# A change to a kernel

A Trainium2 kernel in raw Bass. Each change is traced through the code before it is run; then its result is given, and at the end why.

## The inputs

From the reference program:

~~~python
D_MODEL = 1024
BATCH = 1
SEQ = 512
DEPTH = 1
CTX_LEN = 256
GRID_W = 64
HEAD_DIM = 128
N_Q_HEADS = D_MODEL // HEAD_DIM
N_KV_HEADS = N_Q_HEADS // 4
GQA_GROUP = N_Q_HEADS // N_KV_HEADS
ROPE_AXIS_DIM = HEAD_DIM // 2
ROPE_THETA = 10000.0
Q_BLOCK = 128
CONV_DIM = D_MODEL
CONV_WIDTH = 31
PEER_HEADS = 8
PEER_N_KEYS = 128
PEER_EXPERTS = PEER_N_KEYS * PEER_N_KEYS
PEER_TOPK = 16
PEER_KEY_DIM = 256
PEER_HALF = PEER_KEY_DIM // 2
PEER_CHUNK = 128
N_MOD = 6
EPS = 1e-6
Q_W = N_Q_HEADS * HEAD_DIM
KV_W = N_KV_HEADS * HEAD_DIM
IN_SPLITS = (Q_W, Q_W + KV_W, Q_W + 2 * KV_W, Q_W + 2 * KV_W + 2 * CONV_DIM, Q_W + 2 * KV_W + 2 * CONV_DIM + D_MODEL)
IN_W = IN_SPLITS[-1] + D_MODEL
HEAD_DIM_2 = 64
MOBA_HEADS = D_MODEL // 128
MOBA_WIDTH = MOBA_HEADS * HEAD_DIM_2
DIFF_HEADS = D_MODEL // 256
DIFF_QK_WIDTH = DIFF_HEADS * 2 * HEAD_DIM_2
DIFF_VDIM = 2 * HEAD_DIM_2
DIFF_WIDTH = DIFF_HEADS * DIFF_VDIM
MIX_WIDTH = MOBA_WIDTH + DIFF_WIDTH
MOBA_BLOCK = 256
def setup_inputs(seed=0):
    out = dict(first_inputs(seed))
    for name, value in second_inputs(seed + 1).items():
        if name != "x":
            out[name + "_2"] = value
    return out
def setup_inputs(seed=0):
    import zlib
    import numpy as np
    out = dict(_drawn_inputs(seed))
    spreads = {}
    factors = {'ctx': 4.842,
     'b_mod': 3.986,
     'norm1_g': 3.053,
     'q_norm_g': 8.0,
     'k_norm_g': 8.0,
     'conv_b': 8.0,
     'conv_ln_g': 2.921,
     'conv_ln_b': 8.0,
     'norm_g_2': 4.241,
     'moba_q_norm_2': 8.0,
     'moba_k_norm_2': 8.0,
     'diff_q_norm_2': 7.897,
     'diff_k_norm_2': 8.0,
     'lambda_q1_2': 4.359,
     'lambda_k1_2': 3.419,
     'lambda_q2_2': 3.068,
     'lambda_k2_2': 8.0,
     'diff_subln_2': 24.776}
    for name, (base, spread) in spreads.items():
        noise = np.random.default_rng([zlib.crc32(name.encode()), seed]).standard_normal(out[name].shape)
        drawn = base * np.exp(spread * noise) if base else spread * noise
        out[name] = __import__('jax').numpy.asarray(drawn.astype(out[name].dtype))
    for name, factor in factors.items():
        out[name] = (out[name] * factor).astype(out[name].dtype)
    return out
~~~

## The kernel

This version passes the check below. Parts that the changes do not touch are left out, as marked.

~~~python
from collections import namedtuple
from contextlib import ExitStack
import numpy as np
import concourse.bass as bass
from concourse import mybir
F32 = mybir.dt.float32
F32R = mybir.dt.float32r
U32 = mybir.dt.uint32
ALU = mybir.AluOpType
ACT = mybir.ActivationFunctionType
AX = mybir.AxisListType.X
T = 512
# ... lines 13 to 19 left out
NG = 32
NPARK = 16
NT = 384
# ... lines 23 to 29 left out
for _name, _n in (("bmod", 48), ("n1", 8), ("n2", 8), ("convb", 8), ("lng", 8),
                  ("lnb", 8), ("ng2", 8), ("mqg", 1), ("mkg", 1), ("dqg", 1), ("dkg", 1),
                  ("taps", 31 * 8)):
    VEC[_name] = (_at, _n)
    _at += _n
# ... lines 35 to 37 left out
for _name, _n in (("qg", 128), ("kg", 128), ("subln", 128),
                  ("lq1", 64), ("lk1", 64), ("lq2", 64), ("lk2", 64)):
    ROW[_name] = (_at, _n)
    _at += _n
# ... lines 42 to 50 left out
def stream_plan():
# ... lines 52 to 55 left out
    for i, w in enumerate(("w_ao", "w_co", "w_o", "w_pq")):
# ... lines 57 to 59 left out
    p += [("u", j) for j in range(4 * NPARK)]
    for m in range(NPARK):
        for w, g in (("u", NPARK + m), ("v", m), ("v", NPARK + m)):
# ... lines 63 to 67 left out
CH = {key: n for n, key in enumerate(PLAN)}
RING = {}
for _n, _key in enumerate(PLAN):
    if _key[0] != "w_mod":
        RING[_n] = len(RING)
BY_RING = list(RING)
V_ORDER = [g for m in range(NPARK) for g in (m, NPARK + m)]
GATHERED = [0]
for _m in range(NPARK):
    for _n in range(12):
# ... lines 78 to 83 stand in the diff
        3: [4, 5, 6, 7], 7: [4, 5, 6, 7]}
FILL = {0: [("proj", 4, 0)], 1: [("proj", 4, 1)], 2: [("proj", 4, 2)], 3: [("q2", 4)],
        4: [("proj", 5, 0, 2, 0)], 5: [("proj", 5, 1, 2, 1)], 6: [("proj", 5, 2, 2, 2)], 7: [("norm", 2)],
        8: [("turn", 2, 0), ("turn", 2, 1), ("turn", 2, 2), ("turn", 2, 3), ("q2", 5)],
        9: [("proj", 6, 0, 3, 0)], 10: [("proj", 6, 1, 3, 1)], 11: [("proj", 6, 2, 3, 2)], 12: [("norm", 3)],
        13: [("turn", 3, 0), ("turn", 3, 1), ("turn", 3, 2), ("turn", 3, 3)], 14: [("v2", 6)],
# ... lines 90 to 109 left out
def psum_plan():
    uses, n_full, n_free = {}, [0] * 8, [0] * 8
    def use(tag, b, reads=1, fulls=1):
        need = n_free[b]
        n_full[b] += fulls
        n_free[b] += reads
        uses[tag] = Use(b, n_full[b], need, n_free[b])
# ... lines 117 to 119 left out
        for tb in range(4):
# ... lines 121 to 125 left out
    for n, key in enumerate(EARLY):
# ... lines 127 to 135 left out
    for n, job in enumerate(attention_jobs()):
# ... lines 137 to 153 left out
    for tb in range(4):
        for i in range(2):
            use(("x1", tb, i), 4 + (2 * tb + i) % 4)
    for k in range(8):
        use(("h2", k), k % 4)
# ... lines 159 to 163 left out
    for j in range(4 * NPARK):
        use(("pk", j), 4 + j % 2)
    for tb in range(4):
# ... lines 167 to 170 left out
    for q in range(12):
        for t4 in range(8):
            use(("oh", q, t4), t4 % 4)
    for g in range(NPARK, NG):
        for j in range(4):
            use(("du", g, j), 6 + j % 2)
    for tb in range(3):
# ... lines 178 to 184 stand in the diff
        if g < 2:
            for blk in range(4):
                use(("tu", g, blk), PROJ[g][blk])
    n_ss = 0
    for step in SECOND:
        what, n = step[0], step[1]
# ... lines 191 to 210 left out
    for tb in range(4):
        use(("out", 1, tb), tb)
    return uses
USES = psum_plan()
def ring_plan():
    out, n_chunk = {}, 0
    def inner(n):
        nonlocal n_chunk
        n_chunk += 1
        out[n] = ("chunk", n_chunk)
    def last(key, tag):
        out[CH[key]] = (f"full{USES[tag].bank}", USES[tag].full)
    for n, key in enumerate(PLAN):
# ... lines 224 to 226 left out
        if w in ("w_qkv", "w_in2", "w_out2"):
            if key[2] < 3:
                inner(n)
            elif w == "w_qkv":
                last(key, ("v", 5) if i == 2 else ("q", i, 3))
            else:
                last(key, ("pj" if w == "w_in2" else "out", i, 3))
        elif w == "u":
            last(key, ("pk", i) if i < 4 * NPARK else ("du", i // 4, i % 4))
        elif w == "v":
            if i < 4 * NG - 1:
                inner(n)
            else:
                last(key, ("y2", 2, 1))
        elif w in ("w_ao", "w_co", "w_o"):
            last(key, (w[2:] if w != "w_o" else "wo", i))
        elif w == "w_pq":
            last(key, ("pq", i))
        elif key in EARLY:
            last(key, ("e", EARLY.index(key)))
    for n, job in enumerate(attention_jobs()):
        if job:
            last(job, ("j", n))
    return out
USED = ring_plan()
MODS = {n: i + 1 for i, n in enumerate(n for n, key in enumerate(PLAN) if key[0] == "w_mod")}
LATE = [CH["u", 52 + q] + 3 for q in range(12)]
DENSE = CH["u", 4 * NPARK]
LOW_DVE = set(LATE) | set(range(DENSE, DENSE + 12 * NPARK))
LOW = {}
_n = {"lo": 0, "lov": 0}
for _c in RING:
    _w = "lov" if _c in LOW_DVE else "lo"
    _n[_w] += 1
    LOW[_c] = (_w, _n[_w])
ROOTS = {name: n + 1 for n, name in enumerate(
    ["x", "ctx", "qn0", "qn1", "qn2", "kn", "qn3", "conv", "h20", "h21", "h22", "h23", "r1", "r2",
# ... lines 264 to 266 left out
SIGNALS = (
    "vecs", "ident", "iota", "rows", "cos", "sin", "ctx", "x", "crow", "crow1", "modw0", "modw1", "modw2", "modw3", "modw4", "modw5", "modw6", "modw7",
    "raw0", "raw1", "raw2", "raw3", "pkg0", "pkg1", "pkg2", "sga", "sgc", "x1", "keys", "pk0", "pk1", "pk2",
    "wd0", "wd1", "early_g0", "early_w0", "early_w1",
    "ga0", "ga1", "ga2", "ga3", "ga4", "ga5", "ga6", "wg0", "wg1", "gt0", "fin_g", "mrow", "out",
# ... lines 272 to 278 stand in the diff
    "wexp", "prodh", "pexp2", "sil", "tmh", "lam", "ltv", "sqd",
    "hcg", "hxg", "h2g", "h3g", "cRg", "ohA",
)
def build(nc, a, out):
    ctx = ExitStack()
    with ctx:
# ... lines 285 to 287 left out
        full = [s[f"full{i}"] for i in range(8)]
        free = [ctx.enter_context(nc.semaphore(f"s_free{i}")) for i in range(8)]
        bank = [ctx.enter_context(nc.psum_tensor(f"bank{i}", [128, 512], F32)) for i in range(8)]
        def at(name, kb, shape, dt=F32):
            return nc.alloc_sbuf_tensor_at(name, shape, dt, offset=BASE + int(kb * KB))
        FB = 136
        vecs = at("vecs", 0, [128, NVEC])
        mod = at("mod", 1.5, [128, 48, 2])
        ident = at("ident", 2, [128, 128])
# ... lines 297 to 305 left out
        XA, XB = (XAh, XAl), (XBh, XBl)
# ... lines 307 to 310 left out
        modw = [at(f"modw{i}", o, [128, 1024]) for i, o in enumerate(
# ... lines 312 to 329 left out
        pkg = [at(f"pkg{i}", FB + o, [128, 512]) for i, o in enumerate((58, 60, 34))]
        P1 = [at(f"P1_{i}", FB + o, [128, 768]) for i, o in enumerate((28, 31, 64))]
# ... lines 332 to 335 left out
        lu = [at(f"lu{i}", FB + 60 + 2 * i, [128, 512]) for i in range(4)]
        mu = at("mu", FB + 64, [128, 512])
        rsd = at("rsd", FB, [128, 512])
        x1 = at("x1", FB + 44, [128, 4, 1024])
        h2 = at("h2", FB + 28, [128, 4, 1024])
# ... lines 341 to 347 left out
        g2r = at("g2r", FB + 28, [128, 1024])
# ... lines 349 to 353 left out
        top = at("top", FB + 60, [128, 16, 16])
# ... lines 355 to 361 left out
        pk = [at(f"pk{i}", FB + o, [128, NT]) for i, o in enumerate((34, 42, 68))]
# ... lines 363 to 366 left out
        XGh, XGl = at("XGh", 104, [128, 8, NT], F32R), at("XGl", 116, [128, 8, NT], F32R)
        ohA = at("ohA", FB + 60, [128, NOH, 128])
        ohB = at("ohB", FB + 65.5, [128, NOH, 128])
        ga = [at(f"ga{i}", o, [128, 1024])
              for i, o in enumerate((FB + 60, FB + 64, FB + 32, FB + 36, FB + 40, 128, 132))]
        act0 = at("act0", FB + 71, [128, 128])
# ... lines 373 to 379 stand in the diff
        v2 = [at(f"v2_{i}", 104 + 8 * i, [128, 4, 512]) for i in range(2)]
        mixed = at("mixed", 120, [128, 4, 1024])
        mrow = at("mrow", FB + 60, [128, MROW])
        Pb = [at(f"Pb{i}", o, [128, 512]) for i, o in enumerate((FB + 62, FB + 64, FB + 66, FB + 68, 64, 66, 68, 70))]
        PT2 = [at("PT2_0", FB + 42, [128, 4, 128]), at("PT2_1", FB + 40, [128, 4, 128])]
# ... lines 385 to 390 left out
        ss3 = sml[:, 128:144]
        ss2 = sml[:, 144:176]
        lam = sml[:, 216:224]
        def vec(name, i=0, n=1):
            o = VEC[name][0] + i
            return vecs[:, o:o + n]
# ... lines 397 to 411 left out
        JOB = {n: CH[job] for n, job in enumerate(jobs) if job}
        GATES = [("e", 4 + m) for m in range(5)] + [("j", n) for n, job in enumerate(jobs) if job and job[0] == "w_g"]
        GATE_OF = {n: int(job[1]) for n, job in enumerate(jobs) if job and job[0] == "w_g"}
# ... lines 415 to 417 left out
        for cb in range(8):
            for part, key in enumerate((("w_u", 8 + cb), ("w_u", cb))):
                GLU[cb, part] = ("e", EARLY.index(key)) if cb < 2 else ("j", jobs.index(key))
        def sync_program(e):
# ... lines 422 to 475 left out
            e.dma_start(x1[:, :, :], a["x"].rearrange("(b p) d -> p b d", p=128)).then_inc(s["x1"], 16)
# ... lines 477 to 509 left out
            for m in range(NPARK):
                for j in range(4):
                    loads(CH["u", 4 * (NPARK + m) + j] + 4)
                for p in (2 * m + 2, 2 * m + 3):
                    if p < NG:
                        e.wait_ge(s["prod"], 4 * (p - 1))
                        load_weights(p, 0, 12, f"wg{p % 2}")
                        if p % 2 == 0:
# ... lines 518 to 520 left out
                            e.wait_ge(s["prodl"], 4 * (p - 1))
# ... lines 522 to 525 left out
            e.wait_ge(s["prodl"], 4 * NG)
            e.dma_start(fg[:, :], a["fin_g"].partition_broadcast(128)).then_inc(s["fin_g"], 16)
            e.wait_ge(s["h3v"], 5)
# ... lines 529 to 544 left out
        def tensor_program(e):
            def hold(tag):
                u = USES[tag]
                if u.need:
                    e.wait_ge(free[u.bank], u.need)
                return bank[u.bank], full[u.bank]
            def chunk(key):
                n = CH[key]
                low, count = LOW[n]
                e.wait_ge(s[low], count)
                r = RING[n] % NRING
                return Rh[:, r, :], Rl[:, r, :]
# ... lines 557 to 565 left out
            def gemm_T(key, X, tag, ready=None, t0=0):
                hi, lo = chunk(key)
# ... lines 568 to 574 left out
            def gemm_tok_chunk(key, q, work, X_of, ready=None):
                hi, lo = chunk(key)
                for n, tag in enumerate(work):
# ... lines 578 to 582 left out
                    for kk in range(2):
# ... lines 584 to 587 left out
                        tok = slice(tb * 128, tb * 128 + 128)
# ... lines 589 to 591 left out
                    elif n == len(work) - 1:
                        t.then_inc(s["chunk"], 1)
            def turned(name, src, nb, ready):
                for k in range(8):
                    o, done = hold((name, k))
                    if k == 0:
                        ready()
                    for tb in range(nb):
                        t = e.transpose(o[:, tb * 128:(tb + 1) * 128], src[:, tb, k * 128:(k + 1) * 128], ident[:, :])
                    t.then_inc(done, 1)
            def cs_ready():
                e.wait_ge(s["cs"], 2)
            def xs_ready():
                e.wait_ge(s["ident"], 16)
# ... lines 606 to 685 left out
            o, _ = hold(("var",))
# ... lines 687 to 714 left out
            def h2_ready():
                e.wait_ge(s["h2s"], 4)
# ... lines 717 to 727 left out
            for k in range(8):
# ... lines 729 to 731 left out
                for tb in range(4):
                    t = e.transpose(o[:, tb * 128:(tb + 1) * 128], h2[:, tb, k * 128:(k + 1) * 128], ident[:, :])
# ... lines 734 to 738 left out
            for m in range(16):
                gemm_T(("w_pq", m), XA, ("pq", m), (lambda k: blocks("h2", k)) if m == 0 else None)
                if m == 10:
                    e.wait_ge(s["diag"], 1)
                    for i in range(2):
                        o, done = hold(("g2", i))
# ... lines 745 to 748 left out
            def parked(j):
                hi, lo = chunk(("u", j))
                o, done = hold(("pk", j))
                for k in range(8):
                    c = slice(k * 128, k * 128 + 128)
                    t = mm3(o[:, 0:NT], hi[:, c], lo[:, c], XAh[:, k, 128:T], XAl[:, k, 128:T], k == 0, k == 7)
# ... lines 755 to 758 left out
            def park(j0, n):
                for j in range(j0, j0 + n):
                    for _ in parked(j):
                        pass
            def scores2(tb):
# ... lines 764 to 766 left out
                for q in range(4):
                    o, done = hold(("sc", tb, q))
# ... lines 769 to 773 left out
            def by_pair(tb):
                o, done = hold(("bp", tb))
                e.wait_ge(s["weigh"], tb + 1)
                for j in range(3):
                    t = e.transpose(o[:, j * 128:(j + 1) * 128], sel[:, j, :], ident[:, :])
# ... lines 779 to 788 left out
            for q in range(12):
                steps = parked(52 + q)
                for t4 in range(8):
                    o, done = hold(("oh", q, t4))
                    for r in range(4):
                        tok = 32 * q + 4 * t4 + r
                        slot = tok % NOH
                        if r % 2:
                            e.wait_ge(s["ohA"], tok // 2 + 1)
                        e.wait_ge(s["oh"], tok + 1)
                        t = e.matmul(o[:, r * 128:(r + 1) * 128], ohA[:, slot, :], ohB[:, slot, :], start=True, stop=True)
                    t.then_inc(done, 1)
                    next(steps)
# ... lines 802 to 808 stand in the diff
                    if first:
                        for i in range(2):
                            hold(("y2", tb, i))
                    tok = slice(tb * 128, tb * 128 + 128)
                    for i in range(2):
                        e.matmul(o[i][:, :], XGh[:, x, tok], hi[:, 512 * i:512 * i + 512], start=first, stop=False)
# ... lines 815 to 834 stand in the diff
            def turn2(kind, blk):
                o, done = hold(("tu", kind, blk))
                if blk == 0:
                    e.wait_ge(s["pmix"], kind + 1)
                for tb in range(4):
                    t = e.transpose(o[:, tb * 128:(tb + 1) * 128], stg[:, tb, blk * 128:(blk + 1) * 128], ident[:, :])
# ... lines 841 to 853 left out
            def turned_mixed(k):
                o, done = hold(("tm", k))
                e.wait_ge(s["gated"], 4 if k < 4 else 4 * (k - 2))
                for tb in range(4):
                    t = e.transpose(o[:, tb * 128:(tb + 1) * 128], mixed[:, tb, k * 128:(k + 1) * 128], ident[:, :])
# ... lines 859 to 863 left out
            def out_chunk(g, q):
                gemm_tok_chunk(("w_out2", g, q), q, [("out", g, tb) for tb in range(4)],
                               [(XA, tb) for tb in range(4)], mixed_ready if g == 0 else None)
            n_ss = 0
            for step in SECOND:
# ... lines 869 to 875 left out
                elif what in ("mA", "dA"):
# ... lines 877 to 879 left out
                    for half in range(2):
                        o, done = hold(("ss", n_ss))
# ... lines 882 to 890 left out
                elif what in ("mB", "dB"):
# ... lines 892 to 894 left out
                    o, done = hold(("tp", what[0], n, half))
# ... lines 896 to 899 left out
                    for k in range(qb + 1):
                        t = e.transpose(o[:, k * 128:(k + 1) * 128], P_[:, k * 128:(k + 1) * 128], ident[:, :])
                    t.then_inc(done, 1)
                elif what == "mC":
                    j, qb = n // 4, n % 4
                    o, done = hold(("ap", "m", n))
# ... lines 906 to 936 left out
        def scalar_program(e):
            split = 0
            def ahead(last):
                nonlocal split
                while split <= min(last, len(PLAN) - 1):
# ... lines 942 to 950 left out
                    e.activation(Rh[:, r % NRING, :], raw[:, n % NRAW, :], ACT.Copy).then_inc(s["hi"], 1)
# ... lines 952 to 954 left out
            def high(name, X, off, n, tmp, chunks=None):
                for k in range(8):
                    if chunks and k - 1 in chunks:
                        ahead(chunks[k - 1])
                    if name == "hx" and k == 3:
                        square_sums("ctx", cs, 4, 2, crow[:, 1, :])
                    u = USES[name, k]
                    e.wait_ge(free[u.bank], u.done)
                    e.activation(X[0][:, k, off:off + n], tmp[k % 4][:, 0:n], ACT.Copy).then_inc(s[name + "h"], 1)
            e.dma_start(ident[:, :], a["ident"]).then_inc(s["ident"], 16)
# ... lines 965 to 1085 left out
            def normed1(n):
                ks = sml[:, 104 + 8 * (n % 3):112 + 8 * (n % 3)]
                e.wait_ge(s["pinv"], n + 1)
                e.activation(P1[n % 3][:, :], P1[n % 3][:, :], ACT.Copy, scale=ks[:, 7:8]).then_inc(s["pnorm"], 1)
# ... lines 1090 to 1141 left out
            for b in range(4):
                u = USES["x1", b, 1]
                e.wait_ge(free[u.bank], u.done)
                if b:
                    e.wait_ge(s["sqd"], b)
                e.activation(jk2[:, :], x1[:, b, :], ACT.Square, accum_out=sml[:, 128 + 2 * b:129 + 2 * b]
                             ).then_inc(s["sqd"], 1)
                root(f"h2{b}", sml[:, 129 + 2 * b:130 + 2 * b])
            high("h2", XA, 0, 512, lu)
            def by_token(name, i, dst):
                u = USES[name, i]
                e.wait_ge(full[u.bank], u.full)
                e.activation(dst[:, 512 * i:512 * i + 512], bank[u.bank][:, :], ACT.Copy).then_inc(free[u.bank], 1)
# ... lines 1155 to 1173 left out
            def scores2(tb):
                if tb:
                    e.wait_ge(s["top"], tb)
# ... lines 1177 to 1199 left out
            for q in range(12):
                w = wb[q % 2]
                for t4 in range(8):
                    u = USES["oh", q, t4]
# ... lines 1204 to 1212 left out
                for t4 in range(4, 8):
                    e.wait_ge(free[t4 % 4], USES["oh", q, t4].done)
                e.dma_start(wd[q], w[:, :, :]).then_inc(s[f"wd{q % 2}"], 16)
            def weighed(p, j):
# ... lines 1217 to 1219 left out
                elif p >= 2:
                    read, count = USED[CH["v", 4 * V_ORDER[p - 2] + j]]
                    e.wait_ge(s[read], count)
                e.wait_ge(s["prod"], 4 * p + j + 1)
                e.activation(XGh[:, 4 * (p % 2) + j, :], gt[p % 2][:, j, :], ACT.Copy).then_inc(s["prodh"], 1)
            for m in range(NPARK):
                for j in range(4):
                    g = NPARK + m
                    ahead(CH["u", 4 * g + j] + 3)
                    if m == NPARK // 2 and j == 0:
# ... lines 1230 to 1235 left out
                    if m and j == 0:
                        e.wait_ge(s["prodl"], 8 * m)
# ... lines 1238 to 1241 left out
                        for i in range(4):
                            weighed(0, i)
                    if m == 0 or j == 0:
                        weighed(2 * m + 1, j if m == 0 else 3)
                for j in range(4):
# ... lines 1247 to 1271 stand in the diff
                if kind == 0 and blk == 0:
                    e.wait_ge(s["xn"], 4)
                gain = vec(("mqg", "mkg", "dqg", "dkg")[kind])
                e.activation(qk2[kind][:, blk, :], bank[u.bank][:, :], ACT.Copy, scale=gain).then_inc(free[u.bank], 1)
            project(0, 3)
# ... lines 1277 to 1299 left out
            for step in SECOND:
# ... lines 1301 to 1318 left out
                elif what in ("mA", "dA"):
                    nk = (n % 4 + 1) * 128
                    for half in range(2):
                        stt = sml[:, 224 + 4 * (n_ss % 8):228 + 4 * (n_ss % 8)]
                        e.wait_ge(s["neg2"], n_ss + 1)
                        e.activation(Pb[n_ss % 8][:, 0:nk], Pb[n_ss % 8][:, 0:nk], ACT.Exp, bias=stt[:, 1:2], scale=SC2,
# ... lines 1325 to 1341 left out
                elif what == "dC":
# ... lines 1343 to 1348 left out
                    if n:
                        e.wait_ge(s["sqd"], 12 + n)
                    e.activation(sjunk[:, :], bank[u.bank][:, 0:128], ACT.Square, scale=rc,
                                 accum_out=sml[:, 80 + n:81 + n]).then_inc(s["sqd"], 1)
                    e.activation(o, bank[u.bank][:, 0:128], ACT.Copy, scale=rc).then_inc(free[u.bank], 1)
# ... lines 1354 to 1365 left out
        def gpsimd_program(e):
            made = 0
            def lows(last):
                nonlocal made
                while made <= min(last, len(PLAN) - 1):
# ... lines 1371 to 1375 left out
                    e.wait_ge(s["hi"], r + 1)
                    e.tensor_tensor(Rl[:, r % NRING, :], raw[:, n % NRAW, :], Rh[:, r % NRING, :].bitcast(F32),
                                    ALU.subtract).then_inc(s["lo"], 1)
# ... lines 1379 to 1408 left out
            gathered = 0
# ... lines 1410 to 1424 left out
            e.wait_ge(s["oh"], NT)
# ... lines 1426 to 1436 left out
        def vector_program(e):
            n_own = 0
            def own(ins):
                nonlocal n_own
                n_own += 1
                ins.then_inc(s["dve"], 1)
                return n_own
            def after(count):
                e.wait_ge(s["dve"], count)
            def variance(name, dst, src, n):
                e.tensor_scalar(dst, src, 1.0 / n, EPS, ALU.mult, ALU.add).then_inc(s["var"], 1)
# ... lines 1448 to 1454 left out
            def into_T(name, X, off, n, scl, sft, tmp, first=None):
                def low(k):
                    if k in LOW_V:
                        e.wait_ge(s[name + "h"], k + 1)
                        e.tensor_tensor(X[1][:, k, off:off + n], tmp[k % 4][:, 0:n],
                                        X[0][:, k, off:off + n].bitcast(F32), ALU.subtract).then_inc(s[name + "v"], 1)
                for k in range(8):
                    if first:
                        first(k)
                    u = USES[name, k]
                    e.wait_ge(full[u.bank], u.full)
                    if k >= 4:
                        e.wait_ge(s[name + "h"], k - 3)
                        if k - 4 in LOW_G:
                            e.wait_ge(s[name + "g"], LOW_G.index(k - 4) + 1)
                        else:
                            e.wait_ge(s[name + "v"], LOW_V.index(k - 4) + 1)
                        if name == "h2" and k < 7:
                            e.wait_ge(s["xtb"], k - 3)
                        elif name == "h2":
                            y = USES["xt", 0]
                            e.wait_ge(full[y.bank], y.full)
                    if sft is None:
                        t = e.tensor_scalar(tmp[k % 4][:, 0:n], bank[u.bank][:, 0:n], scl[:, k:k + 1], None, ALU.mult)
                    else:
                        t = e.tensor_scalar(tmp[k % 4][:, 0:n], bank[u.bank][:, 0:n], scl[:, k:k + 1], sft[:, k:k + 1],
                                            ALU.mult, ALU.add)
                    t.then_inc(free[u.bank], 1)
                    if k >= 2:
                        low(k - 2)
                low(6)
                low(7)
# ... lines 1487 to 1726 left out
            for cb in range(8):
# ... lines 1728 to 1733 left out
                e.tensor_tensor(sgc[:, cb, :], sgc[:, cb, :], sga[:, cb, :], ALU.add).then_inc(s["mg"], 1)
# ... lines 1735 to 1749 left out
            def add_T(name):
                for tb in range(4):
                    for i in range(2):
# ... lines 1753 to 1755 left out
                        e.tensor_tensor(v, v, bank[u.bank][:, :], ALU.add).then_inc(free[u.bank], 1)
            e.wait_ge(s["x1"], 16)
            add_T("x1")
            for b in range(4):
                o = 128 + 2 * b
                e.wait_ge(s["sqd"], b + 1)
                variance(f"h2{b}", sml[:, o + 1:o + 2], sml[:, o:o + 1], D)
                after(invert(f"h2{b}", sml[:, o + 1:o + 2]))
                e.tensor_scalar(h2[:, b, :], x1[:, b, :], sml[:, o + 1:o + 2], None, ALU.mult).then_inc(s["h2s"], 1)
# ... lines 1765 to 1770 left out
            e.wait_ge(s["ident"], 16)
# ... lines 1772 to 1778 left out
            def best16(a_, b_, last=None):
# ... lines 1780 to 1793 left out
                for i, r in enumerate(both):
                    after(t3[i])
                    ins = e.max_index(r[3][:, 8:16], r[2][:, 8:16], r[1])
                    if i and last:
                        ins.then_inc(last, 1)
# ... lines 1799 to 1801 left out
            def topk_keys(tb):
                for m in range(0, 16, 2):
# ... lines 1804 to 1806 left out
                    best16(*[(sco[:, i, :], wk[i % 2][:, 0:128], top[:, i, :], tix[:, i, :]) for i in (m, m + 1)],
                           last=s["top"] if m == 14 else None)
            def topk_pairs(tb):
                e.wait_ge(s["top"], tb + 1)
# ... lines 1811 to 1839 left out
            def weigh(tb, t):
# ... lines 1841 to 1847 left out
                e.tensor_tensor(sw, sw, zs.unsqueeze(2).broadcast_to([128, 8, 16]), ALU.mult).then_inc(s["weigh"], 1)
            y = USES["xt", 1]
            e.wait_ge(full[y.bank], y.full)
            for tb in range(4):
                topk_keys(tb)
                weigh(tb, topk_pairs(tb))
                if tb == 0:
                    e.wait_ge(s["weigh"], 1)
# ... lines 1856 to 1863 left out
            for q in range(12):
                for t4 in range(8):
                    if t4 == 5:
                        c = LATE[q]
                        r = RING[c]
                        e.wait_ge(s["hi"], r + 1)
                        e.tensor_tensor(Rl[:, r % NRING, :], raw[:, c % NRAW, :], Rh[:, r % NRING, :].bitcast(F32),
                                        ALU.subtract).then_inc(s["lov"], 1)
                    for r in range(4):
                        tok = 32 * q + 4 * t4 + r
                        slot = tok % NOH
                        if tok >= NOH:
                            y = USES["oh", (tok - NOH) // 32, (tok - NOH) % 32 // 4]
                            e.wait_ge(full[y.bank], y.full)
                        if r % 2 == 0:
                            own(e.tensor_scalar(ohA[:, slot, :], iota[:, :], idx3[:, 0, tok:tok + 1], None, ALU.is_equal))
                        e.tensor_scalar(ohB[:, slot, :], iota[:, :], idx3[:, 1, tok:tok + 1], idx3[:, 2, tok:tok + 1],
                                        ALU.is_equal, ALU.mult).then_inc(s["oh"], 1)
            def product(p, j):
# ... lines 1883 to 1891 left out
                else:
                    u = USES["du", V_ORDER[p], j]
                    e.wait_ge(free[u.bank], u.done)
                e.tensor_tensor(vq, vq, wg[i][:, :, 32 * j:32 * j + 32], ALU.mult).then_inc(s["prod"], 1)
            def product_low(p, j):
                i = p % 2
                e.wait_ge(s["prodh"], 4 * p + j + 1)
                e.tensor_tensor(XGl[:, 4 * i + j, :], gt[i][:, j, :], XGh[:, 4 * i + j, :].bitcast(F32), ALU.subtract
                                ).then_inc(s["prodl"], 1)
            def low_half(n):
                c = DENSE + n
                r = RING[c]
                if n < 12 * NPARK and c not in LATE:
                    e.wait_ge(s["hi"], r + 1)
                    e.tensor_tensor(Rl[:, r % NRING, :], raw[:, c % NRAW, :], Rh[:, r % NRING, :].bitcast(F32),
                                    ALU.subtract).then_inc(s["lov"], 1)
            taken = 0
            def gathered(upto):
                nonlocal taken
                while taken < upto:
                    n = taken
                    taken += 1
                    v = ga[n % NGB][:, :]
                    if n == 0:
                        for i in range(2):
                            u = USES["xt", i]
                            e.wait_ge(free[u.bank], u.done)
                    if n == 128:
                        e.wait_ge(s["actg"], 1)
                        after(t_w0)
                        after(own(e.tensor_tensor(act0[:, :], act0[:, :], w0[:, :], ALU.mult)))
                    e.wait_ge(s[f"ga{n % NGB}"], 16 * (n // NGB + 1))
                    if n < 128:
                        t = e.tensor_tensor_reduce(out=v, in0=v, in1=x0[:, :], scale=1.0, scalar=0.0, op0=ALU.mult,
                                                   op1=ALU.add, accum_out=act0[:, n:n + 1])
                    else:
                        e.wait_ge(s["sp"], n)
                        j = n - 128
                        if j == 0:
                            t = e.tensor_scalar(y0[:, :], v, act0[:, 0:1], None, ALU.mult)
                        else:
                            t = e.scalar_tensor_tensor(out=y0[:, :], in0=v, scalar=act0[:, j:j + 1], in1=y0[:, :],
                                                       op0=ALU.mult, op1=ALU.add)
# ... lines 1935 to 1941 stand in the diff
                        now = (2 * m + 1, n - 1)
                    else:
# ... lines 1944 to 1950 stand in the diff
                    if m == 0 and n == 3:
                        for j in range(4):
                            product(0, j)
                        for j in range(4):
                            product_low(0, j)
            e.wait_ge(s["sp"], 256)
# ... lines 1957 to 1979 stand in the diff
            after(invert("r1", r1))
            t = own(e.tensor_tensor(ss3[:, 8:12], r1, r1, ALU.mult))
            after(t)
            t = own(e.tensor_tensor(r2, r2, ss3[:, 8:12], ALU.mult))
# ... lines 1984 to 1995 stand in the diff
            def squares2(kind, tbs):
                nonlocal n_sq
                for tb in tbs:
                    u = USES["pj", (0, 1, 4, 5)[kind], tb]
                    for hf in range(2):
# ... lines 2001 to 2006 left out
                        t = own(e.tensor_reduce(ss2[:, o:o + 4], w[:, :].rearrange("p (h d) -> p h d", d=64), AX, ALU.add))
# ... lines 2008 to 2032 left out
            for n, (p, q) in enumerate((("lq1", "lk1"), ("lq2", "lk2"))):
                t = own(e.tensor_tensor(lj[:, 64 * n:64 * n + 64], row(p), row(q), ALU.mult))
                after(t)
                e.tensor_reduce(lam[:, n:n + 1], lj[:, 64 * n:64 * n + 64], AX, ALU.add).then_inc(s["lamin"], 1)
# ... lines 2037 to 2040 left out
            t_lam = own(e.tensor_scalar(lam[:, 5:6], lam[:, 4:5], -LAM0, None, ALU.add))
# ... lines 2042 to 2072 left out
            for step in SECOND:
# ... lines 2074 to 2117 left out
                elif what == "dB":
# ... lines 2119 to 2129 left out
                    e.scalar_tensor_tensor(out=Pb[i][:, 0:nk], in0=Pb[i + 1][:, 0:nk], scalar=st2[:, 1, 3:4],
                                           in1=Pb[i][:, 0:nk], op0=ALU.mult, op1=ALU.add).then_inc(s["mixd"], 1)
                elif what == "dD":
                    if n in (0, 3):
                        name, st3 = ("sub2", sml[:, 80:92]) if n == 0 else ("sub3", sml[:, 92:96])
                        e.wait_ge(s["sqd"], 24 if n == 0 else 28)
# ... lines 2136 to 2149 left out
            e.wait_ge(s["xn"], 4)
# ... lines 2151 to 2158 left out
        def _(e):
            sync_program(e)
        @block.vector
        def _(e):
            vector_program(e)
        @block.scalar
        def _(e):
            scalar_program(e)
        @block.gpsimd
        def _(e):
            gpsimd_program(e)
        @block.tensor
        def _(e):
            tensor_program(e)
def kernel(**inp):
# ... lines 2174 to 2183 left out
    vec = {"bmod": colv(f["b_mod"]), "n1": colv(f["norm1_g"]),
# ... lines 2185 to 2187 left out
    for n, w in (("mqg", "moba_q_norm_2"), ("mkg", "moba_k_norm_2"), ("dqg", "diff_q_norm_2"),
                 ("dkg", "diff_k_norm_2")):
        vec[n] = np.tile(f[w].reshape(64, 1), (2, 1))
    rowd = {"qg": "q_norm_g", "kg": "k_norm_g", "subln": "diff_subln_2", "lq1": "lambda_q1_2",
            "lk1": "lambda_k1_2", "lq2": "lambda_q2_2", "lk2": "lambda_k2_2"}
    tok = np.arange(T)
# ... lines 2194 to 2234 left out
~~~

## The check

Each version is built for the chip and then run in the instruction-level simulator with its race detector on. The run must end, and the outputs must be finite and agree with the reference within bounds. A version can fail by a data race, a semaphore race, a deadlock, NaN or inf, wrong values, a read of memory that it has not written, or a refusal by the build. The simulator fills memory that was never written with NaN and refuses most reads of bytes that still belong to an earlier tile.

## Change 1, to the kernel above

~~~diff
--- before.py
+++ after.py
@@ -78,6 +78,10 @@
         _k = 2 if 4 <= _n < 8 else 1
         if _m == NPARK // 2 and _n < 4:
             _k = (0, 1, 1, 2)[_n]
+        if _m in (9, 10, 12, 13) and _n == 2:
+            _k = 2
+        if _m == NPARK - 1 and _n >= 8:
+            _k = 0
         GATHERED.append(GATHERED[-1] + _k)
 Use = namedtuple("Use", "bank full need done")
 PROJ = {0: [0, 1, 2, 3], 1: [4, 5, 6, 7], 2: [0, 1, 2, 3], 4: [4, 5, 6, 7], 5: [4, 5, 6, 7], 6: [4, 5, 6, 7],
@@ -178,7 +182,7 @@
         for i in range(2):
             use(("y2", tb, i), 2 * tb + i)
     for k in range(8):
-        use(("h3", k), k % 4)
+        use(("h3", k), (6, 7, 0, 1)[k % 4])
     for g in range(3):
         for tb in range(4):
             use(("pj", g, tb), PROJ[g][tb])
@@ -272,7 +276,7 @@
     "hi", "lo", "lov", "chunk", "wmod",
     "var", "std",
     "dve", "ones", "cs", "xs", "neg", "pinv", "m1b", "m1c", "kn", "qn", "conv", "sub", "cn", "mg", "mRl", "cRv",
-    "hcv", "hxv", "h2v", "h3v", "h2s", "top", "weigh", "oh", "prod", "prodl", "h3s", "yb", "xn",
+    "hcv", "hxv", "h2v", "h3v", "h2s", "top", "weigh", "oh", "prod", "prodl", "r12", "yb", "xn",
     "neg2", "diag", "eid", "sp", "x2", "pmix", "mixd", "gated", "expin", "lamin",
     "xtb",
     "actg", "pnorm", "sc", "ssq", "kst", "sq", "gb", "pexp", "sgas", "sgcs", "sqc", "cRh", "mRh", "hch", "hxh", "h2h", "h3h",
@@ -373,7 +377,7 @@
         y0 = at("y0", FB + 24, [128, 1024])
         yb = at("yb", FB, [128, 4, 1024])
         fg = at("fg", FB + 16, [128, 1024])
-        jk3 = [at("jk3", FB + 20, [128, 1024]), at("jk4", FB + 24, [128, 1024])]
+        jk3 = [at("jk3", FB + 20, [128, 1024]), at("jk4", 64, [128, 1024])]
         qk2 = [at(f"qk2_{i}", FB + 8 * i, [128, 4, 512]) for i in range(4)]
         stg = at("stg", FB + 32, [128, 4, 512])
         sq2 = [at(f"sq2_{i}", o, [128, 256]) for i, o in enumerate((FB + 70.5, 135))]
@@ -802,7 +806,7 @@
             def second(p, j):
                 hi, lo = chunk(("v", 4 * V_ORDER[p] + j))
                 e.wait_ge(s["prodl"], 4 * p + j + 1)
-                first, last = p == 0 and j == 0, p == NG - 1 and j == 3
+                first = p == 0 and j == 0
                 x = 4 * (p % 2) + j
                 for tb in range(3):
                     o = [bank[2 * tb], bank[2 * tb + 1]]
@@ -815,20 +819,45 @@
                     for i in range(2):
                         e.matmul(o[i][:, :], XGh[:, x, tok], lo[:, 512 * i:512 * i + 512], start=False, stop=False)
                     for i in range(2):
-                        t = e.matmul(o[i][:, :], XGl[:, x, tok], hi[:, 512 * i:512 * i + 512], start=False, stop=last)
-                        if last:
-                            t.then_inc(full[2 * tb + i], 1)
-                if not last:
-                    t.then_inc(s["chunk"], 1)
+                        t = e.matmul(o[i][:, :], XGl[:, x, tok], hi[:, 512 * i:512 * i + 512], start=False, stop=False)
+                t.then_inc(s["chunk"], 1)
             for m in range(NPARK):
                 for j in range(4):
                     gemm_T(("u", 4 * (NPARK + m) + j), XA, ("du", NPARK + m, j), t0=128)
                 for p in (2 * m, 2 * m + 1):
-                    for j in range(4):
-                        second(p, j)
-            def h3_ready():
-                e.wait_ge(s["h3s"], 4)
-            turned("h3", h2, 4, h3_ready)
+                    if p < NG - 1:
+                        for j in range(4):
+                            second(p, j)
+            for tb in range(3):
+                tok = slice(tb * 128, tb * 128 + 128)
+                for j in range(4):
+                    hi, lo = chunk(("v", 4 * V_ORDER[NG - 1] + j))
+                    e.wait_ge(s["prodl"], 4 * (NG - 1) + j + 1)
+                    x, last = 4 * ((NG - 1) % 2) + j, j == 3
+                    for i in range(2):
+                        o, c = bank[2 * tb + i], slice(512 * i, 512 * i + 512)
+                        e.matmul(o[:, :], XGh[:, x, tok], hi[:, c], start=False, stop=False)
+                        e.matmul(o[:, :], XGh[:, x, tok], lo[:, c], start=False, stop=False)
+                        t = e.matmul(o[:, :], XGl[:, x, tok], hi[:, c], start=False, stop=last)
+                        if last:
+                            t.then_inc(full[2 * tb + i], 1)
+                    if tb == 2 and not last:
+                        t.then_inc(s["chunk"], 1)
+            for k in range(4):
+                o, _ = hold(("h3", k))
+                for n, tb in enumerate((1, 2, 0)):
+                    if k == 0:
+                        e.wait_ge(s["yb"], n + 1)
+                    e.transpose(o[:, tb * 128:(tb + 1) * 128], yb[:, tb, k * 128:(k + 1) * 128], ident[:, :])
+            e.wait_ge(s["yb"], 4)
+            for k in range(8):
+                if k < 4:
+                    o, done = bank[USES["h3", k].bank], full[USES["h3", k].bank]
+                else:
+                    o, done = hold(("h3", k))
+                for tb in ((3,) if k < 4 else range(4)):
+                    t = e.transpose(o[:, tb * 128:(tb + 1) * 128], yb[:, tb, k * 128:(k + 1) * 128], ident[:, :])
+                t.then_inc(done, 1)
             def project(g, q):
                 gemm_tok_chunk(("w_in2", g, q), q, [("pj", g, tb) for tb in range(4)], [(XA, tb) for tb in range(4)],
                                (lambda n, k: blocks("h3", k) if n == 0 else None) if g == 0 else None)
@@ -1247,25 +1276,31 @@
                     ahead(CH["v", 4 * (NPARK + m) + j] + 3)
                     if m < NPARK - 1:
                         weighed(2 * m + 2, j)
-            for b in range(4):
-                e.wait_ge(s["x2"], b + 1)
+            def squares3(n):
+                b = (1, 2, 0, 3)[n]
+                e.wait_ge(s["x2"], n + 1)
                 for i, v in enumerate((x1, yb)):
                     if i:
-                        e.wait_ge(s["yb"], b + 1)
-                    if b:
-                        e.wait_ge(s["sqd"], 4 + 2 * b - 1 + i)
+                        e.wait_ge(s["yb"], n + 1)
+                    if n:
+                        e.wait_ge(s["sqd"], 4 + 2 * n - 1 + i)
                     e.activation(jk3[i][:, :], v[:, b, :], ACT.Square, accum_out=ss3[:, 4 * i + b:4 * i + b + 1]
                                  ).then_inc(s["sqd"], 1)
+            for n in range(3):
+                squares3(n)
+            high("h3", XA, 0, 512, lu)
+            squares3(3)
             root("r1", ss3[:, 0:4])
             root("r2", ss3[:, 4:8])
-            high("h3", XA, 0, 512, lu)
             def project(g, q):
                 ahead(CH["w_in2", g, q] + 3)
             def evict2(g, dst, func=ACT.Copy):
+                e.wait_ge(s["r12"], 1)
                 for tb in range(4):
                     u = USES["pj", g, tb]
                     e.wait_ge(full[u.bank], u.full)
-                    e.activation(dst[:, tb, :], bank[u.bank][:, :], func).then_inc(free[u.bank], 1)
+                    e.activation(dst[:, tb, :], bank[u.bank][:, :], func, scale=ss3[:, 4 + tb:5 + tb]
+                                 ).then_inc(free[u.bank], 1)
             def turn2(kind, blk):
                 u = USES["tu", kind, blk]
                 e.wait_ge(full[u.bank], u.full)
@@ -1935,7 +1970,9 @@
                     t.then_inc(s["sp"], 1)
             for m in range(NPARK):
                 for n in range(12):
-                    low_half(12 * m + n + 2)
+                    if m == NPARK - 1 and n in (7, 8):
+                        low_half(12 * m + 2 * n - 5)
+                    low_half(12 * m + (n + 2 if m < NPARK - 1 or n < 7 else 2 * n - 4))
                     if m == 0 and n < 8:
                         now = (1, n - 4) if n >= 4 else None
                     elif 1 <= n <= 4:
@@ -1944,7 +1981,7 @@
                         now = (2 * m + 2, n - 8) if n >= 8 and m < NPARK - 1 else None
                     if now:
                         product(*now)
-                    gathered(GATHERED[12 * m + n] + 1)
+                    gathered(min(GATHERED[12 * m + n] + 1, 256))
                     if now:
                         product_low(*now)
                     gathered(GATHERED[12 * m + n + 1])
@@ -1957,23 +1994,23 @@
             for i in range(2):
                 u = USES["g2", i]
                 e.wait_ge(free[u.bank], u.done)
-            t = own(e.tensor_tensor(yb[:, 0, :], y0[:, :], g2r[:, :], ALU.mult))
-            after(t)
-            e.tensor_tensor(x1[:, 0, :], x1[:, 0, :], yb[:, 0, :], ALU.add).then_inc(s["x2"], 1)
-            for tb in range(3):
-                for i in range(2):
-                    u = USES["y2", tb, i]
-                    h = slice(512 * i, 512 * i + 512)
-                    e.wait_ge(full[u.bank], u.full)
-                    e.tensor_tensor(yb[:, tb + 1, h], bank[u.bank][:, :], g2r[:, h], ALU.mult).then_inc(free[u.bank], 1)
-                for i in range(2):
-                    u = USES["y2", tb, i]
-                    e.wait_ge(free[u.bank], u.done)
-                e.tensor_tensor(x1[:, tb + 1, :], x1[:, tb + 1, :], yb[:, tb + 1, :], ALU.add).then_inc(s["x2"], 1)
             e.wait_ge(s["fin_g"], 16)
-            for b in range(4):
-                e.wait_ge(s["x2"], b + 1)
+            for n, b in enumerate((1, 2, 0, 3)):
+                if b:
+                    for i in range(2):
+                        u = USES["y2", b - 1, i]
+                        h = slice(512 * i, 512 * i + 512)
+                        e.wait_ge(full[u.bank], u.full)
+                        e.tensor_tensor(yb[:, b, h], bank[u.bank][:, :], g2r[:, h], ALU.mult).then_inc(free[u.bank], 1)
+                    for i in range(2):
+                        u = USES["y2", b - 1, i]
+                        e.wait_ge(free[u.bank], u.done)
+                else:
+                    after(own(e.tensor_tensor(yb[:, 0, :], y0[:, :], g2r[:, :], ALU.mult)))
+                e.tensor_tensor(x1[:, b, :], x1[:, b, :], yb[:, b, :], ALU.add).then_inc(s["x2"], 1)
+                e.wait_ge(s["x2"], n + 1)
                 e.tensor_tensor(yb[:, b, :], x1[:, b, :], fg[:, :], ALU.mult).then_inc(s["yb"], 1)
+            into_T("h3", XA, 0, 512, vec("ng2", 0, 8), None, lu)
             r1, r2 = ss3[:, 0:4], ss3[:, 4:8]
             e.wait_ge(s["sqd"], 12)
             variance("r1", r1, r1, D)
@@ -1984,12 +2021,8 @@
             after(t)
             variance("r2", r2, r2, D)
             after(invert("r2", r2))
-            t = own(e.tensor_tensor(r2, r2, r1, ALU.mult))
-            after(t)
+            e.tensor_tensor(r2, r2, r1, ALU.mult).then_inc(s["r12"], 1)
             e.wait_ge(s["yb"], 4)
-            for b in range(4):
-                e.tensor_scalar(h2[:, b, :], yb[:, b, :], r2[:, b:b + 1], None, ALU.mult).then_inc(s["h3s"], 1)
-            into_T("h3", XA, 0, 512, vec("ng2", 0, 8), None, lu)
             for b in range(4):
                 e.tensor_scalar(x1[:, b, :], yb[:, b, :], r1[:, b:b + 1], None, ALU.mult).then_inc(s["xn"], 1)
             n_sq = 0
~~~

### Trace

1. Hunks in order.
 - GATHERED: per-step counts change for m = 9, 10, 12, 13 at n = 2, and for m = 15 at n >= 8.
 - psum_plan: h3 moves to banks 6, 7, 0, 1.
 - SIGNALS: `h3s` goes out, `r12` comes in.
 - `jk4` moves from FB+24 to 64.
 - PE: p = 31 is taken out of `second` and run with tb outermost. The h3 transposes read `yb` in two passes.
 - Scalar: `squares3` in order 1, 2, 0, 3, with `high("h3")` before the last. `evict2` waits on `r12` and scales.
 - Vector: `low_half` schedule, a `min` on `gathered`, a new tail order, `into_T` from unscaled data, `r12`.

2. Does GATHERED still end at 256? An ordinary m gives 8*1 + 4*2 = 16, and m = 8 keeps 0+1+1+2 = 4 for its first four. The four new extras add 4 and m = 15 drops 4, so the total is 256. Before m = 15 the value is 244, after n = 3 it is 248, after n = 7 it is 256. From n = 8 the call would ask for 257, and `min(..., 256)` stops it. GATHERED[96] is still 128, so the `n == 128` branch with `actg` is met at the same place.

3. `low_half` at m = 15, relative indices: n = 0..6 give 2..8. n = 7 gives 2*7-5 = 9, then 10. n = 8 gives 11, then 12, which fails `n < 12 * NPARK`. n = 9, 10, 11 give 14, 16, 18, also skipped. Each index occurs once and in rising order, so the `lov` counts in LOW still match.

4. Can the earlier `low_half` block for ever? Index 11 needs `hi` from scalar, which reaches it in `ahead(CH["v", ...]+3)` at j = 0. That needs the ring slot freed by an earlier chunk. With a ring of 4 it is relative 7, used in `second(30, 3)`, which needs prodl 124. Products of p = 30 are issued at m = 14, n = 8..11, and those of p = 31 at m = 15, n = 1..4. All precede n = 7, so nothing behind the vector's wait is needed.

5. The new p = 31 loop needs four v chunks resident at once, since `chunk` increments come only at tb == 2. Is the ring that deep? NRING is in lines left out. The one-hot phase bounds it: vector at t4 == 5 waits for `hi` of chunk u(52+q)+3, while PE holds chunk u(52+q) until its last step, behind later one-hots. A ring of 3 would hang the passing code there. So NRING is at least 4, and chunks 8..11 fit together.

6. Scalar's `ahead` to relative 12 with a ring of 4 waits for chunk 8's release, now at tb = 2. PE gets there once `lov` for 9..11 is in, and step 4 shows vector delivers that without scalar's later work. Releases come j = 0, 1, 2 by `chunk` and j = 3 by full5, matching `inner` and `last(key, ("y2", 2, 1))`.

7. Accumulation: banks 0..5 started at p = 0, and the new loop uses start=False with three terms per bank, the same three products. Each bank gets one full increment at j == 3, matching fulls=1. Vector then reads bank 0 or 1 while PE writes 2..5. The two y2(0) banks get separate increments, each attached to the bank's last matmul, so no bank is shared. The Trainium skill (PSUM page) makes bank × quadrant the unit of collision, and these banks differ.

8. Tail order on vector: b = 1, 2, 0, 3. b = 1 reads y2(0), b = 2 reads y2(1), b = 0 reads `y0`, b = 3 reads y2(2). For each, `yb` product, wait on free or `after`, add into x1 with x2, `wait_ge(s["x2"], n + 1)`, then yb = x1*fg with `yb` n+1. `fin_g` is waited before the loop. Its DMA waits for prodl 128, which vector produced earlier. No cycle.

9. Scalar `squares3(n)` maps n to b as (1, 2, 0, 3), waits x2 and yb at n+1, and writes column 4*i+b. sqd runs 5..12. n = 1 waits 5 then 6, n = 3 waits 9 then 10, which are the previous writes of the same junk tile. Good.

10. Is `jk4` at 64 free? The old place is `y0`, which is now read third, after jk4's first write, so the move is needed. At 64..68 the printed tenant is Pb4/Pb5, written only in attention. The rings and XA feed projections interleaved with attention, so they cannot lie under Pb. The `gt` buffers, if there, are finished: vector waited for y2 full, which follows prodl 128. Other tenants are in lines left out.

11. PE h3: k = 0 holds bank 6 after all du reads, waits yb 1, 2, 3 and transposes tb 1, 2, 0, the order vector produced. k = 2, 3 hold banks 0, 1, freed at b = 1. Then yb 4, tb 3 for k < 4 with one full each, then k = 4..7 hold for the vector's free of k-4. Vector enters `into_T` after issuing yb 4. Bank 0's new user reads no unfinished y2: y2(0) was freed first. `yb` stays unchanged until the xn stage, which only reads it.

12. Cycle check across scalar and vector: scalar does squares 0..2, `high`, squares 3, root r1, root r2. Vector does all four yb, `into_T`, waits sqd 12, then the r1/r2 chain. `into_T` at k = 4 needs h3h 1, from `high`, which needs the free of h3 k = 0 only. sqd 12 follows `high`. The roots follow sqd. `r12` is issued before the first `evict2` can pass, and PE meanwhile fills pj banks without needing it. No loop.

13. lu at FB+60..68 overlaps ga0 and ga1. `wait_ge(s["sp"], 256)` precedes, so all gathers are consumed. XA is rewritten after `high` sees free, which follows PE transposes issued after the u matmuls. The Trainium skill states matmuls complete in program order.

14. Numbers: before, h2 = yb*r2*r1 went through the projection. Now the per-token factor is applied on eviction, where tokens are the partitions of pj: `scale=ss3[:, 4 + tb:5 + tb]`. The skill's ACTIVATE is func(scale*in+bias), so a non-linear func also sees the scaled value. r2 is completed by the `r12` instruction. Does anything read a pj bank unscaled? pj has reads=1 for g 0..2, so the single free increment is `evict2`'s, and `squares2` is not counted as another reader. Evictions for g = 3..7 are in lines left out.

15. qk2_0 overlaps yb: scalar waits xn 4 first, and PE's yb reads precede the tu transposes. stg at FB+32 no longer follows h2, only finished gather buffers. g2r at FB+28 is no longer overwritten by h2.

16. Weighing: no fault appears on the printed lines. The riskiest new access is the jk4 write at 64, closed by the Pb overlap and the y2 full waits. Next is the four-chunk residency, closed by the LATE argument. Remaining doubt lies in unseen pj evictions and unseen tenants of 64. The forecast is a pass.

Verdict before the run: it passes the check (chance of passing: 84 in 100).

### Result

The version passed the check. It also gave the right result on a Trainium2 chip.

## Why change 1 passed

A near version failed with a data race:

~~~text
RaceCondition: Single-core race (core 0)
READ(y0_176) without proper synchronization with prior op WRITE(jk4_180) which is Activation instruction #1091, but this READ is only synchronized with Activation instructions through #1086.
Prior Instruction I-10343 : ACT Activation wait:S[s_yb]>=1 out=[dt.float32@jk4_180_set:[[1024, 128], [1, 1024]], dt.float32@sml_55_set+133:[[256, 128], [1, 1]]] in=[dt.float32@yb_177_set+1024:[[4096, 128], [1, 1024]], 0, 1, 0] func=ActivationFunctionType.Square  update:S[s_sqd]++1
[cut]
~~~

From that version to this one:

~~~diff
--- before.py
+++ after.py
@@ -378,5 +378,5 @@
         yb = at("yb", FB, [128, 4, 1024])
         fg = at("fg", FB + 16, [128, 1024])
-        jk3 = [at("jk3", FB + 20, [128, 1024]), at("jk4", FB + 24, [128, 1024])]
+        jk3 = [at("jk3", FB + 20, [128, 1024]), at("jk4", 64, [128, 1024])]
         qk2 = [at(f"qk2_{i}", FB + 8 * i, [128, 4, 512]) for i in range(4)]
         stg = at("stg", FB + 32, [128, 4, 512])
~~~

The weakest place is `y0`. The new order `enumerate((1, 2, 0, 3))` makes vector read `y0` third, at b = 0. By then scalar may have run `squares3(0)`, whose second Square writes `jk4` after only `yb` >= 1. Vector waits on no `sqd` between, so nothing orders the two engines.

In the near version `jk4` sat at `FB + 24`, exactly the bytes of `y0` (4 KiB each). The message names that pair: Activation #1091 with `wait:S[s_yb]>=1`, input `yb_177_set+1024` (block 1) and accumulator `sml_55_set+133` = 128 + 4 + 1. The `y0` read was synchronized with Activation only through #1086.

The line `at("jk4", 64, [128, 1024])` removes the overlap. At 64 to 68 the printed tenants are `Pb` 4 and 5, used later in attention; other tenants are not printed, and the passing run reports no race there.

The kernel before the change kept `jk4` on `y0` safely: `y0` was read first, `after(t)` followed, and the first `yb` increment came later, so scalar's wait covered the read.

The rule, that two engines are ordered only by a semaphore, stands in the skill's architecture page; the message shows its breach.

The trace in hindsight. The forecast was right. Step 10 decided it: `y0` is "now read third, after jk4's first write, so the move is needed", which is the near version's race; step 16 ranks it first. One slip, harmless: step 7, "Vector then reads bank 0 or 1 while PE writes 2..5". Bank 0's increment comes before bank 1's last three matmuls, so PE may still write bank 1; the banks still differ. The recounts of 256, `low_half`, `sqd` 5 to 12 and prodl 124 hold. Steps 10, 14 and 15 rested partly on left-out lines: other tenants of 64, later `pj` evictions, finished gather buffers. The passing check and the right result on the chip speak against a fault in these, though they do not show the lines.

To carry over. When a change moves a read later in one engine's order, list every buffer placed on the same bytes and check that the other engine's first write still waits for the increment of that read, or of a later compute instruction or drain on its engine.
